# A change to a kernel

A Trainium2 kernel in Tile. Each change is traced through the code before it is run; then its result is given, and at the end why.

## The inputs

From the reference program:

~~~python
D_MODEL = 1024
BATCH = 1
SEQ = 512
DEPTH = 2
CTX_LEN = 256
GRID_W = 64
HEAD_DIM = 64
N_HEADS_A = 8
N_KV_A = 2
N_HEADS_B = 8
N_KV_B = 2
WINDOW = 128
BLOCK = 128
D_FF = -(-8 * D_MODEL // (3 * 256)) * 256
ROPE_THETA = 10000.0
NORM_EPS = 1e-6
NEG_INF = -1e30
Q_A = N_HEADS_A * HEAD_DIM
KV_A = N_KV_A * HEAD_DIM
Q_B = N_HEADS_B * HEAD_DIM
KV_B = N_KV_B * HEAD_DIM
IN_SIZES = (Q_A, KV_A, KV_A, Q_B, KV_B, KV_B, D_MODEL, D_MODEL)
IN_COLS = Q_A + 2 * KV_A + Q_B + 2 * KV_B + 2 * D_MODEL
kernel_name = "hybrid_dit_window_dense_gqa_prefix"
_drawn_inputs = setup_inputs
def setup_inputs(seed: int = 0) -> dict:
    key = jax.random.key(seed)
    ks = jax.random.split(key, 20)
    f32 = jnp.float32
    nrm = lambda k, shape, s: jax.random.normal(k, shape, f32) * s
    return {
        "x": nrm(ks[0], (BATCH, SEQ, D_MODEL), 1.0),
        "c": nrm(ks[1], (BATCH, D_MODEL), 1.0),
        "ctx": nrm(ks[2], (BATCH, CTX_LEN, D_MODEL), 1.0),
        "c_ctx": nrm(ks[3], (D_MODEL,), 1.0),
        "w_ada": nrm(ks[4], (DEPTH, D_MODEL, 6 * D_MODEL), 0.5 * D_MODEL ** -0.5),
        "b_ada": nrm(ks[5], (DEPTH, 6 * D_MODEL), 0.01),
        "norm1_g": 1.0 + nrm(ks[6], (DEPTH, D_MODEL), 0.02),
        "norm2_g": 1.0 + nrm(ks[7], (DEPTH, D_MODEL), 0.02),
        "w_in": nrm(ks[8], (DEPTH, D_MODEL, IN_COLS), D_MODEL ** -0.5),
        "q_norm_g": 1.0 + nrm(ks[9], (DEPTH, HEAD_DIM), 0.02),
        "k_norm_g": 1.0 + nrm(ks[10], (DEPTH, HEAD_DIM), 0.02),
        "sink_a": nrm(ks[11], (DEPTH, N_HEADS_A), 0.5),
        "w_proj_a": nrm(ks[12], (DEPTH, Q_A, D_MODEL), Q_A ** -0.5),
        "w_proj_b": nrm(ks[13], (DEPTH, Q_B, D_MODEL), Q_B ** -0.5),
        "w_out": nrm(ks[14], (DEPTH, D_MODEL, D_MODEL), D_MODEL ** -0.5),
        "w_ffn_gate": nrm(ks[15], (DEPTH, D_MODEL, D_FF), D_MODEL ** -0.5),
        "w_ffn_up": nrm(ks[16], (DEPTH, D_MODEL, D_FF), D_MODEL ** -0.5),
        "w_ffn_down": nrm(ks[17], (DEPTH, D_FF, D_MODEL), D_FF ** -0.5),
        "final_norm_g": 1.0 + nrm(ks[18], (D_MODEL,), 0.02),
    }
def setup_inputs(seed=0):
    import zlib
    import numpy as np
    out = dict(_drawn_inputs(seed))
    spreads = {}
    factors = {'ctx': 3.101,
     'b_ada': 4.69,
     'norm1_g': 8.0,
     'norm2_g': 6.491,
     'q_norm_g': 8.0,
     'k_norm_g': 8.0,
     'sink_a': 8.0,
     'final_norm_g': 2.905}
    for name, (base, spread) in spreads.items():
        noise = np.random.default_rng([zlib.crc32(name.encode()), seed]).standard_normal(out[name].shape)
        drawn = base * np.exp(spread * noise) if base else spread * noise
        out[name] = __import__('jax').numpy.asarray(drawn.astype(out[name].dtype))
    for name, factor in factors.items():
        out[name] = (out[name] * factor).astype(out[name].dtype)
    return out
~~~

## The kernel

This version passes the check below. Parts that the changes do not touch are left out, as marked.

~~~python
from collections import deque
from contextlib import ExitStack
import numpy as np
import concourse.bacc as bacc
import concourse.bass as bass
import concourse.tile as tile
from concourse import mybir
from concourse.bass_utils import run_bass_kernel_spmd
from concourse.masks import make_identity
F32 = mybir.dt.float32
F32R = mybir.dt.float32r
BF16 = mybir.dt.bfloat16
AF = mybir.ActivationFunctionType
ALU = mybir.AluOpType
AX = mybir.AxisListType
P = 128
D = 1024
KD = D // P
SEQ = 512
CTX = 256
TOK = SEQ + CTX
DEPTH = 2
HD = 64
GRID_W = 64
DFF = 2816
NF = DFF // P
GROUPS = ((0, 7), (7, 7), (14, 8))
UNITS = 34
ADA_RATE = 0.35
FAST = (True, True)
PLAIN = 2
ROPE_LATER = ((0.0, 9.0, 12.0, 5.0), (0.0, 0.0, 0.0, 6.0))
AHEAD = 7
SLOTS = 5
EPS = 1e-6
BIG = 1e30
SCALE = HD ** -0.5
C_QA, C_KA, C_VA, C_QB, C_KB, C_VB, C_GA, C_GB = 0, 512, 640, 768, 1280, 1408, 1536, 2560
SHUF = [(i + 16) % 32 for i in range(32)]
class Weights:
    def __init__(self, nc, pool, ahead):
        self.nc, self.pool, self.ahead = nc, pool, ahead
        self.todo = []
        self.raw = {}
        self.done = {}
        self.at = 0
        self.aux = None
    def add(self, ap):
        self.todo.append(ap)
    def load(self, i):
        if i < len(self.todo) and i not in self.raw and i not in self.done:
            ap = self.todo[i]
            n = ap.shape[1]
            t = self.pool.tile([P, 1024], F32, name=f"wf{i}", tag="wf", bufs=3)
            self.nc.sync.dma_start(out=t[:, :n], in_=ap)
            self.raw[i] = (t, n)
    def split(self, i, engine=None, tiles=None):
# ... lines 58 to 63 left out
        high = lambda: self.nc.scalar.activation(hi[:, :n], t[:, :n], AF.Copy)
        low = lambda: (engine or (self.nc.vector if self.aux is None else self.nc.gpsimd)).tensor_tensor(lo[:, :n], t[:, :n], hi[:, :n], ALU.subtract)
# ... lines 66 to 89 left out
        up = es.enter_context(tc.tile_pool(name="up", bufs=UNITS))
        wp = es.enter_context(tc.tile_pool(name="wp", bufs=3))
        sp = es.enter_context(tc.tile_pool(name="sp", bufs=4))
        psS = es.enter_context(tc.tile_pool(name="psS", bufs=2, space=bass.MemoryType.PSUM))
# ... lines 94 to 97 left out
def drain(gen):
    for _ in gen:
        pass
class Kernel:
    def __init__(self, tc, nc, a, cst, up, wp, sp, psS, psM):
        self.tc, self.nc, self.a = tc, nc, a
        self.cst, self.up, self.wp, self.sp, self.psS, self.psM = cst, up, wp, sp, psS, psM
# ... lines 105 to 109 left out
        self.rate = 1
# ... lines 111 to 114 left out
    def unit(self, s, dt=F32):
        return self.up.tile([P, TOK], dt, name=self.nm(s), tag="u")
# ... lines 117 to 121 left out
        return self.psS.tile([P, 1024], F32, name=self.nm(s), tag="s")
    def small(self, s, shape, bufs=4, dt=F32):
# ... lines 124 to 128 left out
        while self.late and self.late[0][0] <= self.clock:
            self.late.pop(0)[2]()
    def defer(self, us, fn):
        self.n += 1
        self.late.append((self.clock + us, self.n, fn))
        self.late.sort(key=lambda t: t[:2])
    def flush(self):
        while self.late:
            self.late.pop(0)[2]()
    def background(self, n=None):
        for _ in range(self.rate if n is None else n):
            for dot in self.bgload:
                dot()
            self.bgload = self.bg.popleft()() if self.bg else ()
    def split(self, src, hi, lo):
        self.nc.scalar.activation(hi, src, AF.Copy)
        self.nc.vector.tensor_tensor(lo, src, hi, ALU.subtract)
    def weight_order(self, l):
        a, W = self.a, self.W
        idx = {m: i for i, m in enumerate([0, 1, 2, 3, 4, 6, 7, 8, 9, 10] + list(range(12, 28)))}
        win = lambda m: W.add(a["w_in"][l, idx[m]])
        for m in (4, 0, 1, 2):
            win(m)
        for m in range(2):
            W.add(a["w_v"][l, m])
        for m in (3, *range(12, 20), 10, 6, 7, 8, 9, *range(20, 28)):
            win(m)
        for m in range(8):
            W.add(a["w_proj"][l, m])
        for _ in range(2):
            for m in range(8):
                W.add(a["w_out"][l, m])
        if FAST[l]:
            for f in range(2 * PLAIN):
                W.add(a["w_gu"][l, f])
        for g, (f0, fn) in enumerate(GROUPS):
            for f in range(2 * f0, 2 * (f0 + fn)):
                if not FAST[l]:
                    W.add(a["w_gu"][l, f])
            for _ in range(2 if g == len(GROUPS) - 1 else 1):
                for m in range(8):
                    W.add(a[f"w_dn{g}"][l, m])
    def run(self):
        nc, a = self.nc, self.a
        self.xg = self.tc.dram_tile([16, P, TOK], F32, name="gate_scratch")
        self.xs = self.tc.dram_tile([KD, P, TOK], F32, name="x_scratch")
        self.acts = self.tc.dram_tile([NF, P, TOK], F32, name="act_scratch")
# ... lines 176 to 179 left out
        self.xt = [self.unit("x") for _ in range(KD)]
# ... lines 181 to 209 left out
    def first(self, tiles, fourth):
# ... lines 211 to 232 left out
        def prep(i, low=nc.vector):
            hi, lo = (v.rearrange("p (a b) -> p a b", a=2) for v in prep_tiles())
            t = raw.pop(i)
            nc.scalar.activation(hi, t, AF.Copy)
# ... lines 237 to 262 left out
        def finish(half, j):
# ... lines 264 to 269 left out
            for s in range(2):
                m = self.mod[0][s][:, f:f + 4]
                nc.vector.tensor_tensor(m, cv[:, :, s], self.bada[:, 0, f:f + 4], ALU.add)
                if j == 1:
                    nc.vector.scalar_tensor_tensor(m, m, 1.0, self.cols[:, 0, 0, 4 * half:4 * half + 4], ALU.add, ALU.mult)
# ... lines 275 to 303 left out
        rb = self.unit("rbs")
# ... lines 305 to 313 left out
        times, affine, high, low = self.norm_steps(0, 0, 0, TOK, rb)
# ... lines 315 to 319 left out
        times(0)
# ... lines 321 to 326 left out
        times(1)
# ... lines 328 to 332 left out
        for i, (w, (chunks, evac)) in enumerate(zip(ws, tiles)):
            wide = self.wide("d") if i == 2 else None
            for c, (c0, c1) in enumerate(chunks):
# ... lines 336 to 346 left out
        times(2)
# ... lines 348 to 356 left out
        times(3, nc.gpsimd)
# ... lines 358 to 365 left out
        times(4, nc.gpsimd)
        times(5)
        finish(1, 0)
        affine(4)
        times(6)
        high(4)
        low(4)
        times(7)
# ... lines 374 to 378 left out
        self.W.split(3, tiles=prep_tiles())
# ... lines 380 to 386 left out
        for c in fourth[0]:
            drain(self.job(w, c, fourth[1]))
# ... lines 389 to 391 left out
    def ada(self, l, f, both):
# ... lines 393 to 395 left out
        def dot(s):
            junk = self.wp.tile([P, 1024], BF16, name=self.nm("junk"), tag="junk", bufs=1)
            acc = self.small("acc", [P, 1])
            nc.vector.scalar_tensor_tensor(junk, t, 1.0, self.crow[:, s, :], ALU.mult, ALU.mult, accum_out=acc)
            nc.vector.tensor_tensor(self.mod[l][s][:, f:f + 1], acc, self.bada[:, l, f:f + 1], ALU.add)
        return [lambda s=s: dot(s) for s in range(2 if both else 1)]
    def ada_scale(self, l, j, s):
        c = self.mod[l][s][:, (1 + 3 * j) * KD:(2 + 3 * j) * KD]
        self.nc.vector.scalar_tensor_tensor(c, c, 1.0, self.cols[:, l, j, :], ALU.add, ALU.mult)
    def square(self, k, c0, c1, eng=None):
        nc = self.nc
        x = self.xt[k][:, c0:c1]
        if k == 0:
            self.sq = None
            if c0 == 0:
                self.ssq = self.unit("ssq")
            nc.scalar.activation(self.ssq[:, c0:c1], x, AF.Square)
        else:
            t = self.unit("sq")
# ... lines 415 to 418 left out
            (eng or nc.gpsimd).tensor_tensor(self.ssq[:, c0:c1], self.ssq[:, c0:c1], t[:, c0:c1], ALU.add)
    def rstd_cols(self, ps, n, width, out):
        nc = self.nc
        v = self.small("rv", [P, 12])
        nc.scalar.activation(v[:, :n], ps, AF.Identity, bias=self.eps, scale=1.0 / width)
        nc.gpsimd.tensor_tensor(out, v[:, :n], self.mhalf[:, :n], ALU.pow)
    def stats(self, c0, c1):
# ... lines 426 to 428 left out
        for t in range(nt):
            parts = [self.ssq] + ([self.sq] if self.sq else [])
            for i, q in enumerate(parts):
# ... lines 432 to 440 left out
    def norm_steps(self, l, j, c0, c1, rb):
# ... lines 442 to 446 left out
        def times(i, eng=nc.vector):
            t[i] = self.unit("t")
            eng.tensor_tensor(t[i][:, c0:c1], xt[i][:, c0:c1], rb[:, :c1 - c0], ALU.mult)
        def affine(i, eng=nc.gpsimd):
            for s, (t0, t1) in enumerate(((0, SEQ), (SEQ, TOK))):
                b0, b1 = max(c0, t0), min(c1, t1)
                if b1 > b0:
                    x = t[i][:, b0:b1]
                    scale, shift = (self.mod[l][s][:, k * KD + i:k * KD + i + 1] for k in (1 + 3 * j, 3 * j))
                    if eng is nc.scalar:
                        eng.activation(x, x, AF.Identity, bias=shift, scale=scale)
                    else:
                        eng.tensor_scalar(x, x, scale, shift, ALU.mult, ALU.add)
        def high(i):
            if c0 == 0:
                hh[i], hl[i] = self.unit("hh", F32R), self.unit("hl", F32R)
            nc.scalar.activation(hh[i][:, c0:c1], t[i][:, c0:c1], AF.Copy)
        def low(i):
            nc.vector.tensor_tensor(hl[i][:, c0:c1], t[i][:, c0:c1], hh[i][:, c0:c1], ALU.subtract)
        return times, affine, high, low
    def norm(self, l, j, c0, c1, pace):
        def one():
            r = self.stats(c0, c1)
            self.defer(2.0, lambda: two(r))
        def two(r):
            times, affine, high, low = self.norm_steps(l, j, c0, c1, self.spread(r, c0, c1))
            def step(i):
                if i < KD:
                    times(i)
                    affine(i)
                if 1 <= i <= KD:
                    high(i - 1)
                if i >= 2:
                    low(i - 2)
            for i in range(KD + 2):
                self.defer(0.4 + pace * i, lambda i=i: step(i))
        self.defer(2.2, one)
# ... lines 484 to 496 left out
    def job(self, w, chunk, evac, xs=None, pre=None):
# ... lines 498 to 503 left out
        for k, (a, i, b) in enumerate(xs):
            us = self.mm3(ps, w, (a[i], b[i]), k, c0, c1, k == 0, k == len(xs) - 1)
            self.pe(us)
            yield us
        if pre:
            pre()
        evac(ps, c0, c1)
    def dense(self, chunks, evac, xs=None):
        w = self.weight()
        for c in chunks:
            yield from self.job(w, c, evac, xs)
    def dense_first(self, tiles):
        ws = [self.weight(2 - i) for i in range(3)]
        for i in range(max(len(c) for c, _ in tiles)):
            if i:
                self.flush()
            jobs = [self.job(w, chunks[i], evac, pre=self.W.prepare if i else None) for w, (chunks, evac) in zip(ws, tiles) if i < len(chunks)]
            if i:
                for _ in range(6):
                    for job in jobs[:2]:
                        yield next(job)
# ... lines 525 to 536 stand in the diff
            self.nc.tensor.matmul(st[:, 2 * t:2 * t + 2], sq[:, t * P:(t + 1) * P], self.blk, start=True, stop=True)
        self.rstd_cols(st[:, :2 * (n // P)], 2 * (n // P), HD, r)
    def q_tile(self, l, mx, m, n):
        nc = self.nc
        x = self.unit("q")
        self.Q[mx][m] = x
        sq = self.unit("qsq") if mx else None
        nt = n // P
        def evac(ps, c0, c1):
            if mx:
                nc.scalar.activation(sq[:, c0:c1], ps, AF.Square)
                nc.scalar.activation(x[:, c0:c1], ps, AF.Copy, scale=self.qkg[:, l, 0:1])
            else:
                nc.scalar.activation(x[:, c0:c1], ps, AF.Copy, scale=-SCALE)
            if c1 < n:
                return
# ... lines 553 to 562 stand in the diff
            self.defer(3.0, scale)
        def scale():
            r = self.rq[:, m, :nt, :]
            nc.vector.tensor_scalar(r, r, SCALE, None, ALU.mult)
            nc.vector.tensor_scalar(self.nrq[:, m, :nt, :], r, -1.0, None, ALU.mult)
        return evac
    def k_tile(self, l, mx):
        nc = self.nc
        x = self.unit("k")
        sq = self.unit("ksq") if mx else None
        def evac(ps, c0, c1):
            if mx:
                nc.scalar.activation(sq[:, c0:c1], ps, AF.Square)
                nc.scalar.activation(x[:, c0:c1], ps, AF.Copy, scale=self.qkg[:, l, 1:2])
            else:
                nc.scalar.activation(x[:, c0:c1], ps, AF.Copy)
            if c1 == TOK:
                if mx:
                    self.defer(1.5, stat)
                else:
                    self.rope(x)
                    self.defer(6.0, done)
        def stat():
            r = self.small("rk", [P, 12])
            self.head_stats(sq, TOK, r)
            self.defer(3.0, lambda: widen(r))
        def widen(r):
            rx = self.unit("rkx")
            nc.vector.tensor_copy(rx.rearrange("p (a d) -> p a d", d=64), r.unsqueeze(2).to_broadcast([P, 12, 64]))
            self.defer(1.6, lambda: scale(rx))
        def scale(rx):
# ... lines 594 to 597 left out
            nc.vector.tensor_tensor(x, x, rb[:, :TOK], ALU.mult)
            self.rope(x)
            self.defer(5.0, done)
        def done():
            self.K[mx] = [(self.unit("kh", F32R), self.unit("kl", F32R)) for _ in range(2)]
            for half in range(2):
                for g in range(2):
# ... lines 605 to 607 left out
                    if half == 0:
                        nc.scalar.activation(hi[r0:r0 + 64], src, AF.Copy)
                        nc.vector.tensor_tensor(lo[r0:r0 + 64], src, hi[r0:r0 + 64], ALU.subtract)
                    else:
                        nc.scalar.activation(hi[r1:r1 + 64], src, AF.Copy)
                        nc.vector.tensor_copy(lo[r1:r1 + 64], lo[r0:r0 + 64])
        return evac
    def v_tiles(self):
        nc = self.nc
        w = [self.weight(2), self.weight(1)]
        self.V = self.vp.tile([P, TOK // P, 4, P], F32R, name=self.nm("v"), tag="v")
        for t in range(TOK // P):
            ps = self.bank("v")
            ts = slice(t * P, (t + 1) * P)
            for k in range(KD):
                wh, wl = w[k // 4]
                ks = slice((k % 4) * 256, (k % 4 + 1) * 256)
                nc.tensor.matmul(ps[:, :256], self.hh[k][:, ts], wl[:, ks], start=(k == 0), stop=False)
                nc.tensor.matmul(ps[:, :256], self.hl[k][:, ts], wh[:, ks], start=False, stop=False)
                nc.tensor.matmul(ps[:, :256], self.hh[k][:, ts], wh[:, ks], start=False, stop=(k == KD - 1))
                self.pe(3 * pe_us(256))
                yield
            self.split(ps[:, :256].rearrange("p (g d) -> p g d", g=4), self.V[:, t, :, 0:64], self.V[:, t, :, 64:128])
# ... lines 631 to 635 left out
    def att_queries(self, u):
# ... lines 637 to 640 left out
        for i in range(2):
            h0, l0 = (0, 64) if i == 0 else (64, 0)
            c = slice(i * P, (i + 1) * P)
            nc.scalar.activation(st[h0:h0 + 64, c], q[h0:h0 + 64], AF.Copy)
            nc.gpsimd.tensor_tensor(st[l0:l0 + 64, c], q[h0:h0 + 64], st[h0:h0 + 64, c], ALU.subtract)
    def att_scores(self, u, i):
# ... lines 647 to 663 left out
        if mx == 0:
# ... lines 665 to 673 left out
            else:
                mk = self.mask[:, 3 * P:]
            nc.vector.tensor_tensor_reduce(sv, sv, mk, 1.0, self.nsink[:, c:c + 1], ALU.add, ALU.min, ngm)
        else:
            mxc = self.small("mx", [P, 1], 4)
            nc.vector.tensor_reduce(mxc, s, AX.X, ALU.max)
            nc.vector.tensor_scalar(ngm, mxc, self.nrq[:, hp, n, i:i + 1], None, ALU.mult)
        u[i] = (s, ngm)
    def att_exp(self, u, i):
        nc = self.nc
        l, mx, n, hp = u["l"], u["mx"], u["n"], u["hp"]
        s, ngm = u[i]
        if i == 0:
            u["den"] = self.small("den", [P, 2, 2], 4)
        den = u["den"]
        pt = u["p", i] = self.unit("p")
        sc = self.rq[:, hp, n, i:i + 1] if mx else -1.0
        nc.scalar.activation(pt[:, :len(u["kt"]) * P], s, AF.Exp, bias=ngm, scale=sc, accum_out=den[:, 0, i:i + 1])
# ... lines 692 to 698 stand in the diff
        if u["mx"] == 0:
            nc.vector.tensor_tensor(den[:, 0, :], den[:, 0, :], den[:, 1, :], ALU.add)
# ... lines 701 to 710 stand in the diff
            u["pt"] = [self.pp.tile([P, 6, 256], F32R, name=self.nm("pt"), tag="pt", bufs=4) for _ in range(2)]
        j0 = 2 * c
        jn = min(2, len(u["kt"]) - j0)
        if jn <= 0:
            return None
        ps = self.bank("pt")
        for j in range(jn):
            for i in range(2):
                o = (2 * j + i) * P
                nc.tensor.transpose(ps[:, o:o + P], u["p", i][:, (j0 + j) * P:(j0 + j + 1) * P], self.ident)
        dst = [t[:, j0:j0 + jn, :].rearrange("p a b -> p (a b)") for t in u["pt"]]
        return ps[:, :jn * 256], dst
    def att_values(self, u):
        nc = self.nc
        mx, hp, kt = u["mx"], u["hp"], u["kt"]
        av = u["av"] = self.bank("av")
        for j, t in enumerate(kt):
            v = self.V[:, t, 2 * mx + hp // 2, :]
            for x in range(2):
                nc.tensor.matmul(av[:, :256], v, u["pt"][x][:, j, :], start=(j == 0 and x == 0), stop=(j == len(kt) - 1 and x == 1))
    def att_bottom(self, u):
        u["bot"] = self.tp.tile([64, 256], F32, name=self.nm("bot"), tag="bot", bufs=2)
        self.nc.scalar.activation(u["bot"], u["av"][64:128, :256], AF.Copy)
    def att_sum(self, u):
        n = u["n"]
        y = self.Q[u["mx"]][u["hp"]]
        for i in range(2):
            c = slice(i * P, (i + 1) * P)
            self.nc.vector.tensor_tensor(y[i * 64:(i + 1) * 64, n * P:(n + 1) * P], u["av"][0:64, c], u["bot"][:, c], ALU.add)
    def attention(self, units, tail=()):
        nc = self.nc
        N = len(units)
        at = lambda i: units[i] if 0 <= i < N else None
        aux = []
        credit = 0.0
        for i in range(N + 4):
            credit += ADA_RATE
            a, t, v, y = at(i), at(i - 2), at(i - 3), at(i - 4)
            def high(r):
                if r:
                    nc.scalar.activation(r[1][0], r[0], AF.Copy)
            def low(r):
                if r:
                    nc.vector.tensor_tensor(r[1][1], r[0], r[1][0], ALU.subtract)
            b = at(i - 1)
            if y:
                self.att_sum(y)
            if b:
                self.att_exp(b, 1)
# ... lines 760 to 766 stand in the diff
            low(r)
            yield i
            r = self.att_transpose(t, 1) if t else None
            high(r)
            if self.W.aux:
                aux = list(self.W.aux.popleft())
            elif credit >= 1:
                credit -= 1
                aux = list(self.bgload)
                self.bgload = self.bg.popleft()() if self.bg else ()
            if aux:
                aux.pop(0)()
            if i >= N:
                cut = 0 if i == N else 2 if i < N + 3 else 3
                now, tail = tail[:cut], tail[cut:]
                for act, _ in now:
                    act()
# ... lines 784 to 799 left out
            if i >= N:
# ... lines 801 to 804 left out
    def load_gates(self, m, n):
        if m < 8:
            self.gate[m] = [self.unit("ga"), self.unit("gb")]
# ... lines 808 to 814 left out
    def branch(self, Y, b, i):
        y = self.Q[b][i]
        Y[b][i] = []
        def act():
            hi, lo = self.unit("yh", F32R), self.unit("yl", F32R)
            Y[b][i] += [hi, lo]
            self.nc.scalar.activation(hi[:, :self.n_tok], y[:, :self.n_tok], AF.Copy)
# ... lines 822 to 827 left out
    def mix(self, units, fill, us, share, rest=0.0, tail=()):
        N = len(units)
        at = lambda i: units[i] if 0 <= i < N else None
        size, work = [], []
        for i in range(N + 4):
# ... lines 833 to 843 left out
        rate = (us + sum(work)) / sum(size)
        due = 0.0
        self.W.aux = deque()
        for i in self.attention(units, tail):
            due += max(rate * size[i] - work[i], 0.0) / 5
# ... lines 849 to 857 left out
    def gates(self, base, n, chunks):
        nc = self.nc
        for m in range(8):
            t = self.unit("g")
            def evac(ps, c0, c1, t=t, m=m):
                nc.scalar.activation(t[:, c0:c1], ps, AF.Copy)
                if c1 == n:
                    nc.scalar.dma_start(out=self.xg[base + m][:, :n], in_=t[:, :n])
            yield from self.dense(chunks, evac)
    def load_tables(self):
        for t, src in ((self.cos, "cos"), (self.sin, "sin"), (self.mask, "mask")):
            self.nc.sync.dma_start(out=t, in_=self.a[src])
    def layer(self, l):
        with self.tc.tile_pool(name="tp", bufs=1, reuse_waits="tile") as self.tp:
            self.cos, self.sin, self.mask = (self.tp.tile([P, n], F32, name=self.nm(s), tag=s) for s, n in (("cos", SEQ), ("sin", SEQ), ("mask", 5 * P)))
# ... lines 873 to 875 left out
            self.cos = self.sin = self.mask = None
        self.rest(l, Y)
    def mixers(self, l):
        nc, tc = self.nc, self.tc
        last = l == DEPTH - 1
        n = SEQ if last else TOK
        nb = n // P
        chunks = [(0, 512)] if last else [(0, 384), (384, 768)]
        halves = [(0, 256), (256, 512)] if last else chunks
        kchunks = [(0, 384), (384, 768)]
        streams = ((0, 0, SEQ), (1, SEQ, n))
        gus = 64 * 3 * sum(pe_us(c1 - c0) for c0, c1 in chunks)
        self.Q = [[None] * 4, [None] * 4]
        self.K = [None, None]
        start = [(kchunks, self.k_tile(l, 0)), (halves, self.q_tile(l, 0, 0, n)), (halves, self.q_tile(l, 0, 1, n))]
        if l == 0:
            with tc.tile_pool(name="ap", bufs=3) as self.ap:
                self.first(start, (chunks, self.q_tile(l, 0, 2, n)))
            nc.sync.dma_start(out=self.crow, in_=self.a["crow"].to_broadcast([P, 2, D]))
            nc.scalar.activation(self.crow, self.crow, AF.Silu)
            nc.vector.tensor_scalar(self.nsink, self.sink, -1.0, None, ALU.mult)
            for f in list(range(16, 24)) + list(range(32, 40)) + list(range(24, 32)):
                self.bg.append(lambda f=f: self.ada(l, f, not last))
        else:
            drain(self.dense_first(start))
            drain(self.dense(chunks, self.q_tile(l, 0, 2, n)))
        self.xt = None
        with tc.tile_pool(name="vp", bufs=1) as self.vp, tc.tile_pool(name="pp", bufs=4) as self.pp:
            self.rate = 1
            self.rate = 0
            drain(self.v_tiles())
            self.rate = 1
            units = self.units_of(l, 0, nb)
            for u in units[:2]:
                self.att_queries(u)
            drain(self.dense(chunks, self.q_tile(l, 0, 3, n)))
            nc.scalar.activation(self.small("warm", [P, 1], 1), self.eps, AF.Exp)
            self.rate = 0
            fill = self.gates(0, n, chunks)
            self.mix(units, fill, gus, 0.6)
            drain(fill)
            self.rate = 1
            self.K[0] = None
            self.rq = self.small("rq", [P, 4, 6, 2], 1)
            self.nrq = self.small("nrq", [P, 4, 6, 2], 1)
            drain(self.dense(kchunks, self.k_tile(l, 1)))
            units = self.units_of(l, 1, nb)
            for m in range(4):
                if m == 3:
                    for u in units[:2]:
                        self.att_queries(u)
                drain(self.dense(chunks, self.q_tile(l, 1, m, n)))
            self.rate = 0
            fill = self.gates(8, n, chunks)
            Y = [[None] * 4, [None] * 4]
            self.n_tok = n
            self.gate = {}
            self.mix(units, fill, gus, 0.4, 5.0, [self.branch(Y, b, i) for b in range(2) for i in range(4)][:7])
            self.load_gates(0, n)
            for step in self.branch(Y, 1, 3):
                step()
            self.sigmoid(0, n)
            drain(fill)
            self.hh = self.hl = self.Q = self.V = None
        return Y
    def rest(self, l, Y):
# ... lines 942 to 944 left out
        n = SEQ if last else TOK
        chunks = [(0, 512)] if last else [(0, 384), (384, 768)]
        halves = [(0, 256), (256, 512)] if last else chunks
        streams = ((0, 0, SEQ), (1, SEQ, n))
        with ExitStack() as es:
# ... lines 950 to 956 left out
            if not fast:
                self.feed(l, last, n, chunks, halves, streams)
        if fast:
            with tc.tile_pool(name="xa", bufs=1, reuse_waits="tile") as self.xa:
                self.gate_up(l, last, n, tq)
            with tc.tile_pool(name="xp", bufs=1, reuse_waits="tile") as self.xp:
                self.down(l, last, n, chunks, halves, streams)
    def merge(self, n, halves, Y):
# ... lines 965 to 967 left out
        for m in range(8):
            self.load_gates(m + 1, n)
            self.rate = int(m > 0)
            wh, wl = self.weight()
            hi, lo = self.unit("mh", F32R), self.extra("ml", F32R)
            g = gate[m]
            for h, (c0, c1) in enumerate(halves):
                cs = slice(c0, c1)
                for b in range(2):
# ... lines 977 to 979 left out
                    nc.vector.tensor_tensor(g[b][:, cs], g[b][:, cs], ps, ALU.mult)
                nc.gpsimd.tensor_tensor(g[0][:, cs], g[0][:, cs], g[1][:, cs], ALU.add)
                if h == 0:
                    self.sigmoid(m + 1, n)
                self.defer(1.2, lambda g=g, hi=hi, lo=lo, cs=cs: self.split(g[0][:, cs], hi[:, cs], lo[:, cs]))
# ... lines 985 to 987 left out
    def residual(self, l, streams, ps, x, c0, c1, gate):
        for s, t0, t1 in streams:
            b0, b1 = max(c0, t0), min(c1, t1)
            if b1 > b0:
                self.nc.vector.scalar_tensor_tensor(x[:, b0:b1], ps[:, b0 - c0:b1 - c0], self.mod[l][s][:, gate:gate + 1],
                                                    x[:, b0:b1], ALU.mult, ALU.add)
    def project(self, l, last, n, halves, streams, mt):
        nc = self.nc
        self.xt = []
        def load_x(m):
            if m < 8:
                x = self.unit("x")
# ... lines 1000 to 1004 left out
        for i, c in enumerate(halves):
            for m in range(8):
                if i == 0:
                    load_x(m + 2)
                def evac(ps, c0, c1, m=m):
                    self.residual(l, streams, ps, self.xt[m], c0, c1, 16 + m)
                    self.defer(0.2, lambda: self.square(m, c0, c1))
                drain(self.dense([c], evac, mt))
# ... lines 1013 to 1021 left out
        self.rate = 0
# ... lines 1023 to 1025 left out
    def feed(self, l, last, n, chunks, halves, streams):
# ... lines 1027 to 1029 left out
        for g, (f0, fn) in enumerate(GROUPS):
            act, tiles = [], []
            for f in range(fn):
                s = self.unit("s")
                hi, lo = self.unit("ah", F32R), self.extra("al", F32R)
                def ev_gate(ps, c0, c1, s=s):
                    nc.scalar.activation(s[:, c0:c1], ps, AF.Silu)
                def ev_up(ps, c0, c1, s=s, hi=hi, lo=lo):
                    nc.vector.tensor_tensor(s[:, c0:c1], s[:, c0:c1], ps, ALU.mult)
                    self.split(s[:, c0:c1], hi[:, c0:c1], lo[:, c0:c1])
                if g == 0 and f < 2:
                    tiles += [(halves, ev_gate), (halves, ev_up)]
                    if f == 1:
                        drain(self.dense_first(tiles[:3]))
                        self.rate = 1
                        drain(self.dense(*tiles[3]))
                else:
                    drain(self.dense(chunks, ev_gate))
                    drain(self.dense(chunks, ev_up))
                act.append((hi, lo))
            self.down_group(l, last, chunks, halves, streams, g == len(GROUPS) - 1, act)
        if last:
            self.flush()
    def down_group(self, l, last, chunks, halves, streams, end, act, step=lambda m: None):
        nc = self.nc
        if end and not last:
# ... lines 1056 to 1059 left out
        for i, c in enumerate(halves if end else [chunks]):
            for m in range(8):
                def evac(ps, c0, c1, m=m):
                    self.residual(l, streams, ps, self.xt[m], c0, c1, 40 + m)
                    if end:
                        self.defer(0.2, lambda: self.square(m, c0, c1))
                        if i and not last:
                            x = self.xt[m]
                            self.defer(3.0, lambda: nc.scalar.dma_start(out=self.xs[m][:, :SEQ], in_=x[:, :SEQ]))
                step(m)
                drain(self.dense([c] if end else c, evac, act))
            if end:
# ... lines 1072 to 1075 left out
    def high(self, op, j, x, hw):
        self.H[op][j] = self.up.tile([P, TOK], F32R, name=self.nm("H"), tag="u")
        self.nc.scalar.activation(self.H[op][j][:, :hw], x, AF.Copy)
    def low(self, op, j, x, hw, eng=None):
        (eng or self.nc.vector).tensor_tensor(self.H[op][j][:, hw:2 * hw], x, self.H[op][j][:, :hw], ALU.subtract)
    def modulated(self, l, i, t, c0, c1, eng):
        for s, (t0, t1) in enumerate(((0, SEQ), (SEQ, TOK))):
            b0, b1 = max(c0, t0), min(c1, t1)
            if b1 > b0:
                x = t[:, b0 - c0:b1 - c0]
                scale, shift = (self.mod[l][s][:, k * KD + i:k * KD + i + 1] for k in (4, 3))
                if eng is self.nc.scalar:
                    eng.activation(x, x, AF.Identity, bias=shift, scale=scale)
                else:
                    eng.tensor_scalar(x, x, scale, shift, ALU.mult, ALU.add)
    def norm_half(self, l, n, c0, c1):
# ... lines 1092 to 1094 left out
        t = self.t0 = [None] * KD
        def one():
            r = self.stats(c0, c1)
            self.defer(2.0, lambda: two(r))
        def two(r):
            rb = self.spread(r, c0, c1)
            def step(i):
                if i < KD:
                    t[i] = self.tq.tile([P, hw], F32, name=self.nm("t"), tag="t", bufs=15)
                    nc.vector.tensor_tensor(t[i], self.xt[i][:, c0:c1], rb[:, :hw], ALU.mult)
                    self.modulated(l, i, t[i], c0, c1, nc.gpsimd)
                if 1 <= i <= KD:
                    self.high("21" if i > 4 else "11", (i - 1) % 4, t[i - 1], hw)
                if i >= 2:
                    self.low("21" if i > 5 else "11", (i - 2) % 4, t[i - 2], hw)
            for i in range(KD + 2):
                self.defer(0.4 + 2.0 * i, lambda i=i: step(i))
        self.defer(2.2, one)
    def gate_up(self, l, last, n, tq):
        nc = self.nc
        hw = n // 2
        H, xt, t0 = self.H, self.xt, self.t0
        lo_, hi_ = slice(0, hw), slice(hw, 2 * hw)
# ... lines 1118 to 1120 left out
        def prod(ps, w, off, op, first):
            wh, wl = w
            for j in range(4):
                ks = slice(off + j * P, off + (j + 1) * P)
                x = H[op][j]
                for i, (a, b) in enumerate(((wl, x[:, lo_]), (wh, x[:, hi_]), (wh, x[:, lo_]))):
# ... lines 1127 to 1138 left out
        def split_high(src, dst):
            nc.scalar.activation(dst[0], src, AF.Copy)
# ... lines 1141 to 1148 left out
        def prep_g(f):
            if f < NF:
                S[f]["A1"] = op2(self.wp, 1024, "w", 3)
                self.split(S[f]["G"], *S[f]["A1"])
        def prep_s(f):
            if f < NF:
                s = S[f]["S"] = self.xa.tile([P, 1024], F32, name=self.nm("S"), tag="S", bufs=1)
                G, U = S[f]["G"], S[f]["U"]
                nc.vector.scalar_tensor_tensor(s[:, :512], U[:, :512], -1.0, U[:, 512:], ALU.mult, ALU.subtract)
                nc.vector.tensor_tensor(s[:, 512:], G[:, :512], U[:, :512], ALU.add)
        def prep_s2(f):
            if f < NF:
                G, s = S[f]["G"], S[f]["S"]
                nc.gpsimd.tensor_tensor(G[:, :512], G[:, :512], s[:, :512], ALU.subtract)
                nc.gpsimd.tensor_tensor(G[:, 512:], G[:, 512:], G[:, :512], ALU.add)
        def prep_13(f):
            if f < NF:
                new_13(f)
                self.split(S[f]["S"], *S[f]["S13"])
# ... lines 1168 to 1192 left out
        def ev_s1(f):
            S[f]["s"] = self.unit("s")
            nc.scalar.activation(S[f]["s"][:, lo_], S[f]["a"], AF.Copy)
        def ev_c11(f):
            s = S[f]["s"][:, lo_]
            nc.vector.tensor_tensor(s, S[f]["b"], s, ALU.add)
        def ev_sum(f, cs):
            if cs is lo_:
                S[f]["t"] = self.unit("t")
            nc.scalar.activation(S[f]["t"][:, cs], S[f]["a"], AF.Copy)
# ... lines 1203 to 1205 left out
        def silu1(f):
            s = S[f]["s"][:, lo_]
            nc.scalar.activation(s, s, AF.Silu)
        def ev_c12(f):
            nc.scalar.activation(S[f]["s"][:, hi_], S[f]["a"], AF.Silu)
        def ev_act(f):
            s = S[f]["s"][:, :n]
            nc.vector.tensor_tensor(s, s, S[f]["t"][:, :n], ALU.mult)
# ... lines 1214 to 1217 left out
        t, tt = [None] * KD, []
        def plain(i, half, ws, ps=None):
            ps = self.bank("d")[:, :hw]
            for k in range(KD):
# ... lines 1222 to 1224 left out
                nc.tensor.matmul(ps, wl[:, ks], x[:, lo_], start=k == 0, stop=False)
                nc.tensor.matmul(ps, wh[:, ks], x[:, hi_], start=False, stop=False)
                nc.tensor.matmul(ps, wh[:, ks], x[:, lo_], start=False, stop=k == KD - 1)
# ... lines 1228 to 1230 left out
            cs = hi_ if half else lo_
            if i % 2 == 0:
                if not half:
                    S[f]["s"] = self.unit("s")
                evs.append(lambda: nc.scalar.activation(S[f]["s"][:, cs], ps, AF.Silu))
            else:
                evs.append(lambda: nc.vector.tensor_tensor(S[f]["s"][:, cs], S[f]["s"][:, cs], ps, ALU.mult))
        evs = deque()
        def times(i, eng):
            t[i] = (self.tq.tile([P, hw], F32, name=self.nm("t"), tag="t", bufs=15) if i < KD - 1 else self.unit("t"))[:, :hw]
            nc.vector.tensor_tensor(t[i], xt[i][:, c0:c1], rb[:, :hw], ALU.mult)
            self.modulated(l, i, t[i], c0, c1, eng)
# ... lines 1243 to 1250 left out
        load_g(PLAIN)
        load_u(PLAIN)
        load_u(PLAIN + 1)
        self.flush()
        r = self.stats(c0, c1)
        drain(g)
# ... lines 1257 to 1259 left out
        for k in range(KD + 2):
            if k < KD:
                times(k, (nc.gpsimd, nc.scalar)[k % 2])
            if 1 <= k <= KD:
                self.high("12" if k <= 4 else "22", (k - 1) % 4, t[k - 1], hw)
            if k >= 2:
                self.low("12" if k < 6 else "22", (k - 2) % 4, t[k - 2], hw)
            if k == 2:
                drain(g)
            if k == 5:
                evs.popleft()()
                drain(plain(2, 0, w[2]))
                new_13(PLAIN)
                self.W.split(self.W.at, tiles=S[PLAIN]["S13"])
            if k == 9:
                evs.popleft()()
        jobs = [plain(i, 1, w[i]) for i in range(2)]
        for k in range(KD + 1):
            for g in jobs:
                next(g, None)
        drain(plain(2, 1, w[2]))
        for j in J:
            nc.vector.tensor_tensor(t[j], t[j], t[j + 4], ALU.subtract)
            nc.vector.tensor_tensor(t0[j], t[j], t0[j], ALU.subtract)
            if j % 2 == 0:
                u = self.unit("t1")
                tt.extend((u[:, lo_], u[:, hi_]))
            nc.vector.tensor_tensor(tt[j], t0[j], t[j + 4], ALU.add)
            self.high("T2", j, t0[j], hw)
            if j:
                self.low("T2", j - 1, t0[j - 1], hw)
        self.low("T2", 3, t0[3], hw)
        for i in range(KD):
            spill(i)
        evs.popleft()()
        evs.popleft()()
        store(0)
        load_g(PLAIN + 1)
        prep_s(PLAIN)
        prep_g(PLAIN)
        prep_s2(PLAIN)
        for j in J:
            nc.vector.tensor_tensor(t0[j + 4], t0[j + 4], t0[j], ALU.add)
            self.high("T3", j, t[j], hw)
            self.low("T3", j, t[j], hw)
        evs.popleft()()
        w3 = self.W.get(-1)
        drain(plain(3, 0, w3))
        for j in J:
            self.high("T1", j, tt[j], hw)
            self.low("T1", j, tt[j], hw)
        evs.popleft()()
        drain(plain(3, 1, w3))
        w = w3 = None
# ... lines 1314 to 1323 stand in the diff
            self.low("T4", j, t0[j + 4], hw)
        ev_c11(PLAIN)
        load_g(PLAIN + 2)
        tq.close()
        with self.tc.tile_pool(name="pa", bufs=1, side="right", reuse_waits="tile") as pa:
            raw = {}
            def prefetch(i):
                raw[i] = pa.tile([P, TOK], F32, name=self.nm("ar"), tag="ar", bufs=SLOTS)
                nc.sync.dma_start(out=raw[i][:, :n], in_=self.acts[i][:, :n])
            def act(i):
                hi, lo = self.unit("ah", F32R), self.unit("al", F32R)
                self.split(raw[i][:, :n], hi[:, :n], lo[:, :n])
                self.act.append((hi, lo))
            self.act = []
            for f in range(PLAIN, NF):
                end = f == NF - 1
                nf = f + 1
                bg = not last and PLAIN + 2 <= f and not end
                q6(f)
                if end:
                    act(0)
                    prefetch(SLOTS)
                prep_s(nf)
                if f > PLAIN:
                    silu1(f)
                    ev_diff(f - 1, lo_)
                prep_g(nf)
                prep_s2(nf)
                r7(f)
                ev_sum(f, lo_)
                if f > PLAIN:
# ... lines 1355 to 1358 left out
                if end:
# ... lines 1360 to 1367 left out
                ev_sum(f, hi_)
                ev_diff(f, hi_)
                prep_13(nf)
                if end:
# ... lines 1372 to 1379 left out
                if end:
# ... lines 1381 to 1390 left out
                if f > PLAIN:
# ... lines 1392 to 1394 left out
            for i in range(4, AHEAD):
                act(i)
                if i == 5:
                    ev_diff(NF - 1, lo_)
# ... lines 1399 to 1401 left out
        self.rate = 0
    def down(self, l, last, n, chunks, halves, streams):
# ... lines 1404 to 1409 left out
        def ready(f):
            if f < NF:
                hi = self.unit("ah", F32R)
                lo = self.unit("al", F32R) if f < GROUPS[0][1] else self.xp.tile([P, TOK], F32R, name=self.nm("al"), tag="x", bufs=18)
# ... lines 1414 to 1418 left out
        def load_x():
            m = len(self.xt)
            if m < 8:
                x = self.unit("x")
# ... lines 1423 to 1429 left out
        self.rate = int(not last)
        for g, (f0, fn) in enumerate(GROUPS):
            act, self.act = self.act[:fn], []
            def step(m):
                load_x()
                f = f0 + fn + m
                if g + 1 < len(GROUPS) and m < GROUPS[g + 1][1]:
                    load(f + 2)
                    ready(f)
                if not last and m % 2:
                    self.defer(2.2, lambda: self.background(1))
            self.down_group(l, last, chunks, halves, streams, g == len(GROUPS) - 1, act, step)
        self.rate = 0
        if last:
            self.flush()
    def final(self, c0, c1, end):
        nc = self.nc
        n = c1 - c0
        tiles = [(k0, kn, self.unit("o")[:, :kn * n].rearrange("p (k t) -> p k t", k=kn)) for k0, kn in ((0, 1), (1, 2), (3, 3), (6, 2))]
        def one():
            r = self.stats(c0, c1)
            if end:
                k0, kn, o = tiles[2]
                for k in range(kn):
                    nc.scalar.activation(o[:, k, :], self.xt[k0 + k][:, c0:c1], AF.Copy, scale=self.fcol[:, k0 + k:k0 + k + 1])
            self.defer(3.0, lambda: two(r))
        def two(r):
            rb = self.spread(r, c0, c1)
            if end:
                rs = self.unit("rbs")
                nc.scalar.activation(rs[:, :n], rb[:, :n], AF.Copy)
            def group(i):
                k0, kn, o = tiles[i]
                for k in range(kn):
                    if end and i == 2:
                        nc.gpsimd.tensor_tensor(o[:, k, :], o[:, k, :], rs[:, :n], ALU.mult)
                    else:
                        nc.vector.scalar_tensor_tensor(o[:, k, :], self.xt[k0 + k][:, c0:c1], self.fcol[:, k0 + k:k0 + k + 1], rb[:, :n], ALU.mult, ALU.mult)
                (nc.sync if i % 2 else nc.scalar).dma_start(out=self.a["out"][k0:k0 + kn, :, c0:c1].rearrange("k p t -> p k t"), in_=o)
            for i in range(len(tiles)):
                self.defer(2.5 * i, lambda i=i: group(i))
        self.defer(2.2, one)
def _rope_tables():
    rows = SEQ // GRID_W
# ... lines 1474 to 1478 left out
    c, s = np.cos(ang), np.sin(ang)
# ... lines 1480 to 1486 left out
def kernel(x, c, ctx, c_ctx, w_ada, b_ada, norm1_g, norm2_g, w_in, q_norm_g, k_norm_g, sink_a,
# ... lines 1488 to 1493 left out
    cos, sin = _rope_tables()
# ... lines 1495 to 1501 left out
    arrays = {
# ... lines 1503 to 1512 left out
        "cos": cos, "sin": sin, "mask": mask,
# ... lines 1514 to 1520 left out
    for g, (f0, fn) in enumerate(GROUPS):
# ... lines 1522 to 1525 left out
    aps["out"] = nc.dram_tensor("out", (KD, P, SEQ), F32, kind="ExternalOutput").ap()
# ... lines 1527 to 1532 left out
    return np.ascontiguousarray(out.reshape(D, SEQ).T).reshape(1, SEQ, D)
~~~

## The check

Each version is built for the chip and then run in the instruction-level simulator with its race detector on. The run must end, and the outputs must be finite and agree with the reference within bounds. A version can fail by a data race, a semaphore race, a deadlock, NaN or inf, wrong values, a read of memory that it has not written, or a refusal by the build. The simulator fills memory that was never written with NaN and refuses most reads of bytes that still belong to an earlier tile. Tile gives a tile its slot at its first write; tiles of one tag take their slots in the order in which the code first writes them, while other ready work may be reordered; a deadlock over slots is found when the kernel is built.

## Change 1, to the kernel above

~~~diff
--- before.py
+++ after.py
@@ -525,12 +525,19 @@
             for job in jobs:
                 yield from job
     def rope(self, x):
+        for step in self.rope_steps(x):
+            step()
+    def rope_steps(self, x):
         nc = self.nc
         sw, t = self.unit("sw"), self.unit("rt")
-        nc.gpsimd.tensor_tensor(t[:, :SEQ], x[:, :SEQ], self.cos, ALU.mult)
-        nc.vector.stream_shuffle(sw[:, :SEQ], x[:, :SEQ], SHUF)
-        nc.vector.tensor_tensor(sw[:, :SEQ], sw[:, :SEQ], self.sin, ALU.mult)
-        nc.vector.tensor_tensor(x[:, :SEQ], t[:, :SEQ], sw[:, :SEQ], ALU.add)
+        def shuffle():
+            nc.gpsimd.tensor_tensor(t[:, :SEQ], x[:, :SEQ], self.cos, ALU.mult)
+            nc.vector.stream_shuffle(sw[:, :SEQ], x[:, :SEQ], SHUF)
+        def times():
+            nc.vector.tensor_tensor(sw[:, :SEQ], sw[:, :SEQ], self.sin, ALU.mult)
+        def add():
+            nc.vector.tensor_tensor(x[:, :SEQ], t[:, :SEQ], sw[:, :SEQ], ALU.add)
+        return shuffle, times, add
     def head_stats(self, sq, n, r):
         st = self.bank("hst")
         for t in range(n // P):
@@ -553,10 +560,11 @@
             if mx:
                 self.defer(1.5, stat)
             put_off = ROPE_LATER[mx][m]
-            if put_off:
-                self.defer(put_off, lambda: self.rope(x))
-            else:
-                self.rope(x)
+            for i, step in enumerate(self.rope_steps(x)):
+                if put_off:
+                    self.defer(put_off + 1.5 * i, step)
+                else:
+                    step()
         def stat():
             r = self.rq[:, m, :nt, :]
             self.head_stats(sq, n, r.rearrange("p t h -> p (t h)"))
@@ -692,7 +700,7 @@
         if mx == 0:
             c = l * 8 + 2 * hp + i
             nc.scalar.activation(den[:, 1, i:i + 1], self.sink[:, c:c + 1], AF.Exp, bias=ngm)
-    def att_normalise(self, u, end=False):
+    def att_normalise(self, u):
         nc = self.nc
         den = u["den"]
         rec = self.small("rec", [P, 2], 4)
@@ -701,10 +709,7 @@
         nc.vector.reciprocal(rec, den[:, 0, :])
         for i in range(2):
             pt = u["p", i][:, :len(u["kt"]) * P]
-            if end and i == 0:
-                nc.scalar.activation(pt, pt, AF.Copy, scale=rec[:, i:i + 1])
-            else:
-                nc.gpsimd.tensor_scalar(pt, pt, rec[:, i:i + 1], 1.0, ALU.mult, ALU.mult)
+            nc.gpsimd.tensor_scalar(pt, pt, rec[:, i:i + 1], 1.0, ALU.mult, ALU.mult)
     def att_transpose(self, u, c):
         nc = self.nc
         if c == 0:
@@ -760,7 +765,7 @@
             if a:
                 self.att_scores(a, 0)
             if b:
-                self.att_normalise(b, i == N)
+                self.att_normalise(b)
             yield i
             r = self.att_transpose(t, 0) if t else None
             high(r)
@@ -1314,10 +1319,10 @@
         H["12"] = None
         p1(PLAIN)
         prep_24(PLAIN)
-        prep_13(PLAIN)
         evs.popleft()()
         store(1)
         ev_s1(PLAIN)
+        prep_13(PLAIN)
         p2(PLAIN)
         for j in J:
             self.high("T4", j, t0[j + 4], hw)
~~~

### Trace

1. The diff, hunk by hunk.
 - `rope` becomes a loop over `rope_steps(x)`. This returns `shuffle, times, add` over two `up` tiles of tag "u" (`sw`, `t`), plus `x`, `self.cos` and `self.sin`.
 - `q_tile.evac` issues those steps at once, or defers them at `put_off + 1.5 * i`.
 - `att_normalise` loses `end`. The ScalarE copy with `scale=rec` for head 0 of the last unit becomes a GpSimd `tensor_scalar`.
 - The call in `attention` loses its second argument.
 - In `gate_up`, `prep_13(PLAIN)` moves from after `prep_24(PLAIN)` to after `evs.popleft()()`, `store(1)`, `ev_s1(PLAIN)`, and still precedes `p2(PLAIN)`.

2. Closures in `rope_steps`. `sw`, `t` and `x` are locals of one call, so each call binds its own tiles. In `evac` the loop passes `step` itself to `defer`, as an argument evaluated on the spot. It is not a lambda over the loop variable, so no late binding occurs. With i = 0, 1, 2 the three closures are `shuffle`, `times` and `add`.

3. Order inside one rope. `defer` appends `(self.clock + us, self.n, fn)` and sorts on the first two fields. All three calls occur at one clock value, because nothing between them calls `pe`. For `ROPE_LATER[0][1] = 9.0` the offsets are 9.0, 10.5, 12.0; for 12.0 they are 12.0, 13.5, 15.0; for 5.0 they are 5.0, 6.5, 8.0; for the second mixer's 6.0 they are 6.0, 7.5, 9.0. The keys increase, and both the timed loop and `flush` pop from the front, so `shuffle` always precedes `times`, and `times` precedes `add`. `t` and `sw` are written by `shuffle` before any read, over `[:, :SEQ]`, and every later read uses the same columns. Nothing unwritten is read.

4. The immediate path. `ROPE_LATER[0][0]` and `ROPE_LATER[1][0..2]` are 0.0, so `step()` runs three times in a row. That is the old instruction sequence: GpSimd product, shuffle, sine product, sum. `k_tile` calls `self.rope(x)`, which also runs all three before `done` is deferred. Identical code results.

5. Does `add` now come too late for a reader of `x`? The next reader is `att_queries` (through `q`); later `att_sum` overwrites parts of `x`. For m = 1 of the first mixer, `add` is due 12 us after its last evacuation. In between stand at least half of the m = 2 projection and `v_tiles`. With layer 0's chunks the projection is 2 chunks × 8 × 3 matmuls of 384 columns, about 48 × 0.16 = 7.7 us. `v_tiles` is 6 × 8 × 3 = 144 matmuls of 256 columns, about 144 × 0.107 = 15.4 us at the warm rate in the Trainium skill's tensor engine page. The sum, about 19 us with half of that projection, exceeds 12 before the first `att_queries`.

6. m = 2: `add` is due at 15.0 us, against 15.4 us of `v_tiles` alone. That margin is thin, but the first two units' queries precede the m = 3 projection, so the third unit comes later still. If a unit of pair 2 were among the first two, the old 12 us would already lean on the same span. The m = 3 projection adds another 7.7 us in layer 0, and about 5 us in layer 1 with one 512-column chunk.

7. m = 3: both mixers call `att_queries(units[:2])` before the m = 3 projection, so neither of those units uses pair 3. `add` falls 8 us into the first mix and 9 us into the second. If `units_of` runs block by block inside each pair, pair 3 starts at unit 18 in layer 0 (6 blocks) and at unit 12 in layer 1, tens of microseconds away. If it ran pair inside block, unit 3 would be queried in one of the first iterations, and the 3 us shift could overtake it. `units_of` and the place of the in-loop `att_queries` call are left out, so this cannot be closed. It remains a possible wrong-value fault, not a demonstrated one. It could not be a race, since dependencies follow traced order.

8. Do `self.cos` and `self.sin` still exist when late steps run? They are read inside the closures, and `self.cos = self.sin = self.mask = None` comes in `layer`, in a passage partly left out. The last delayed rope finishes 9 us into the second mix, which runs `N + 4` iterations with 16 or 24 units plus a fill of 64 × 3 matmuls per chunk, above 40 us. The tables are still bound, and `tp` is open.

9. Slots of tag "u", second mixer, in code order. `hh`/`hl` take 16, `Q` of both mixers 8, `K[1]` 4: 28. One gate tile makes 29. The `p` tiles of units b and t make 33, or perhaps 34 when the next unit's first exponential comes before a release. Two rope tiles held for 3 us could ask for more than `UNITS = 34`. Is that a cycle? A waiting `p` or `g` tile needs `add` to be issued. `times` and `add` read only `x`, `t`, `sw` and the tables; they first-write no tile and depend on no waiting exponential. They are ready work, may be moved ahead of the blocked write, and then free both slots. The rope pair itself, if blocked, waits for a `p` tile whose last transpose depends on already traced normalisation and not on the rope of pair 3, unless that unit is a pair 3 unit. The demand delays but forms no visible cycle.

10. The tile() calls now come at evacuation, up to 12 us before `shuffle`. A slot is given at the first write, so nothing is held meanwhile; the first write still stands where the old deferred rope put it.

11. `att_normalise`. `pt` is an SBUF float32 `up` tile and `rec` is an SBUF `[P, 2]` tile, so GpSimd touches no PSUM. The in-place product with `rec[:, i:i + 1]` and then 1.0 equals the removed copy with scale. All other units already compute head 1 and head 0 in this form. `rec` is written by VectorE's `reciprocal` before it, a traced cross-engine dependency, and the transpose readers follow by trace. The single caller drops its second argument, so the signature matches.

12. `prep_13(PLAIN)`. It calls `new_13(f)`, then `self.split(S[f]["S"], *S[f]["S13"])`. The S13 tiles were first lent to the fourth weight at `k == 5` (`self.W.split(self.W.at, tiles=S[PLAIN]["S13"])`), read as `w3` by `plain(3, 0, w3)` and `plain(3, 1, w3)`. Both drains are traced before either position, so the new tiles cannot replace a weight still to be read.

13. Do the crossed calls need S13? `evs.popleft()()` multiplies `S[f]["s"]` by a PSUM bank; `ev_s1` copies `S[f]["a"]` to a new `s` unit. Neither reads S13 nor writes `S[f]["S"]`, a distinct key. `store` is left out, but its argument 1 is a plain product, not PLAIN = 2. The consumer side keeps its place: `r7` and `q5` in the loop read S13, and both still follow. `p1(PLAIN)` preceded `prep_13` before as well.

14. Could the move make a slot cycle? `ev_s1` first-writes an "u" tile before the S13 tiles now. It depends on `p1`, which does not need the new S13, since `p1` was traced ahead of it in both versions. S13's old holders are released by `plain(3, 1)`, also earlier. Evacuating two PSUM results sooner only loosens the banks. No cycle follows.

15. Weighing. The normalisation and the `prep_13` move close on printed lines. The rope split keeps its order, and its slot demand resolves through ready VectorE work. The riskiest new access is the delayed `add` on `Q[mx][3]` at 8 and 9 us, together with the extra slot demand. It is covered by the queries for `units[:2]` preceding that tile, and by the likely pair-major unit order, which is not printed. The forecast is a pass.

Verdict before the run: it passes the check (chance of passing: 83 in 100).

### Result

The version deadlocked.

~~~text
DeadlockException: Deadlock detected!
Tile wa_720_3638 (needed by I-3639, InstDMACopy from kernel.py::395) is waiting for a slot of tag 'wf' of pool 'wp' (bufs=3); all of that tag's slots are held by wa_656_3330, wf23_3412, wf24_3556.
Tile p_694_3523 (needed by I-3524, InstActivation from kernel.py::699) is waiting for a slot of tag 'u' of pool 'up' (bufs=34); all of that tag's slots are held by g_671_3409, hh_102_505, hh_105_531, hh_107_537, hh_109_543, hh_65_327, hh_80_382, hh_89_439, hh_97_469, hl_103_506, hl_106_532, hl_108_538, hl_110_544, hl_66_328, hl_81_383, hl_90_440, hl_98_470, kh_626_3174, kh_628_3176, kl_627_3175, kl_629_3177, p_677_3448, p_683_3481, p_689_3503, q_13_132, q_143_922, q_14_133, q_15_137, q_592_3007, q_614_3112, q_633_3214, q_650_3314, rt_664_3399, sw_663_3398.
Tile S_707_3580 (needed by I-3581, InstMatmult from kernel.py::665) is waiting for a slot of tag 's' of pool 'psS' (bufs=2); all of that tag's slots are held by S_690_3505, S_695_3525.
If the tiles on a line above must be live at the same time, raise bufs= for their tag or give some of them another tag.
  line 1532, in kernel: with tile.TileContext(nc) as tc:
~~~

## Trying a fix

The `up` line lists all 34 slots: 16 `hh`/`hl`, 8 `q`, 4 `kh`/`kl`, `g_671`, `p_677`, `p_683`, `p_689`, `sw_663` and `rt_664`; `p_694` is the 35th. The rope pair belongs to `ROPE_LATER[1][3] = 6.0`. `put_off + 1.5 * i` leaves `shuffle` at 6.0, before `p_694`'s first write, but moves `times` and `add` to 7.5 and 9.0, likely behind VectorE work that needs that exponential, such as `reciprocal` on `den`. Thus the pair is not freed. `S_707` waits for `S_690`, which `p_694`'s activation likely reads; `wa_720` is likely also a consequence. A repair must finish `add` by 6.0. Starting 3.0 earlier does so and keeps the steps apart, without more slots. The first mixer's 5.0 also carries a pair into its exponentials, so it gets the same shift.

~~~diff
--- before.py
+++ after.py
@@ -30,5 +30,5 @@
 FAST = (True, True)
 PLAIN = 2
-ROPE_LATER = ((0.0, 9.0, 12.0, 5.0), (0.0, 0.0, 0.0, 6.0))
+ROPE_LATER = ((0.0, 9.0, 12.0, 2.0), (0.0, 0.0, 0.0, 3.0))
 AHEAD = 7
 SLOTS = 5
~~~

The second mixer's steps fall at 3.0, 4.5 and 6.0, so `add` stands where `shuffle` stood, ahead of `p_694`, and both temporaries can leave. Before that write the listed tiles fit in 34. The earlier start meets fewer `p` tiles, though a `qsq` may still be live. The first mixer has four fewer `q` tiles, and its `add` returns to 5.0. Unprinted code or a later hidden deadlock over the moved `prep_13` remains the main risk. Chance of passing: 80 in 100.

The patched version passed the check.

The pass confirms that the earlier start clears this deadlock; by the code the three steps stay 1.5 apart. The patched version was not run on a chip. It cures the fault for the check, giving up 3.0 of the delay before `shuffle`. The first mixer's 2.0 was not tested alone. "must finish `add` by 6.0" is too strict: it is enough that `add` is traced before the blocked request, and the message itself names other repairs, such as a larger `bufs`. Its place behind VectorE work was a guess at left-out lines: the message shows that the pair was held, not what kept `add` back.

## Why change 1 failed

The deciding rule, from the message and the code: everything live together has to fit in `bufs=34`, and a waiting tile gets a slot only from work that can be reached while it waits. Before the change the four rope instructions were issued together at 6.0, so the pair's last reader stood next to its first write and ahead of the fourth `p` tile. Without the pair, the listed tiles plus that one make 33.

On a chip. The build stops while the instructions are being ordered, so no program exists and nothing reaches a chip.

The trace in hindsight. Step 9 reached the place and the count, 33 or 34 before the two rope tiles, then dismissed it: "They are ready work, may be moved ahead of the blocked write". The message shows the pair still held, so having no visible unmet operand did not get `add` done. The step did not show that `add` is traced before the `p` tile's request.

Its remark on a blocked rope pair does not bear on this run, in which the pair already holds two slots and the `p` tile waits. The printed loop gave the warning: `att_exp(b, 1)` stands before `att_transpose(t, 0)`, so the fourth `p` tile is wanted before unit 0's tiles are freed. 28 + 1 + 4 + 2 = 35 exceeds 34. Step 15 repeated the error.

Step 7's possible late `add` on pair 3 was not shown by the failing run, since the build stopped. The patched version puts `add` back at 5.0 and 6.0, and its values passed, so the later times of 8 and 9 remain untested for values.

To carry over. When a deferred helper is split into steps, count the temporaries it now holds between steps against the pool's `bufs` at the busiest request. If the sum exceeds it, show that the releasing step can be reached while that request waits. Tracing it before the request is the plain way; seeing no unmet operand in the printed lines is not enough.
